# A change to a kernel

A Trainium2 kernel in Tile. Each change is traced through the code before it is run; then its result is given, and at the end why.

## The inputs

From the reference program:

~~~python
D_MODEL = 1024
BATCH = 1
SEQ = 128
DEPTH = 2
DEC_BATCH = 1
DEC_SEQ = 1024
PAST_LEN = 128
GRID_W = 64
N_MIXERS = 2
N_HYENA = (DEPTH + 1) // 2
N_ATTN = DEPTH // 2
N_HEADS = 8
HEAD_DIM = D_MODEL // (2 * N_HEADS)
V_DIM = 2 * HEAD_DIM
ROPE_THETA = 10000.0
ROT_FREQS = HEAD_DIM // 4
Q_BLOCK = 128
HYENA_ORDER = 2
SHORT_W = 3
EMB_BANDS = 16
EMB_DIM = 1 + 2 * EMB_BANDS
FILTER_HIDDEN = 64
DECAY_TARGET = 1e-2
DECAY_PCT_SHORT = 0.3
DECAY_PCT_LONG = 1.5
D_FF = 2816
EPS = 1e-6
kernel_name = "hyena_diffattn_prefix_dit_step"
_drawn_inputs = setup_inputs
def setup_inputs(seed: int = 0) -> dict:
    key = jax.random.key(seed)
    ks = iter(jax.random.split(key, 40))
    D = D_MODEL
    def nrm(shape, s):
        return jax.random.normal(next(ks), shape, jnp.float32) * s
    return {
        "x_prompt": nrm((BATCH, SEQ, D), 1.0),
        "x_sample": nrm((DEC_BATCH, DEC_SEQ, D), 1.0),
        "cache_k": nrm((DEC_BATCH, N_ATTN, N_HEADS, PAST_LEN, V_DIM), 1.0),
        "cache_v": nrm((DEC_BATCH, N_ATTN, N_HEADS, PAST_LEN, V_DIM), 1.0),
        "c": nrm((DEC_BATCH, D), 1.0),
        "c_ctx": nrm((D,), 1.0),
        "w_ada": nrm((DEPTH, D, 6 * D), 0.5 * D ** -0.5),
        "b_ada": nrm((DEPTH, 6 * D), 0.01),
        "norm_w": 1.0 + nrm((DEPTH, 4, D), 0.05),
        "hy_w_in": nrm((N_HYENA, D, 3 * D), D ** -0.5),
        "hy_b_in": nrm((N_HYENA, 3 * D), 0.01),
        "hy_w_short": nrm((N_HYENA, SHORT_W, 3 * D), SHORT_W ** -0.5),
        "hy_b_short": nrm((N_HYENA, 3 * D), 0.01),
        "hy_f_w1": nrm((N_HYENA, EMB_DIM, FILTER_HIDDEN), EMB_DIM ** -0.5),
        "hy_f_b1": nrm((N_HYENA, FILTER_HIDDEN), 0.1),
        "hy_f_freq": 1.0 + nrm((N_HYENA, FILTER_HIDDEN), 0.05),
        "hy_f_w2": nrm((N_HYENA, FILTER_HIDDEN, FILTER_HIDDEN), FILTER_HIDDEN ** -0.5),
        "hy_f_b2": nrm((N_HYENA, FILTER_HIDDEN), 0.1),
        "hy_f_w3": nrm((N_HYENA, FILTER_HIDDEN, 2 * D), FILTER_HIDDEN ** -0.5),
        "hy_d_bias": nrm((N_HYENA, D), 0.5),
        "hy_w_out": nrm((N_HYENA, D, D), D ** -0.5),
        "hy_b_out": nrm((N_HYENA, D), 0.01),
        "at_w_qkv": nrm((N_ATTN, D, 3 * D), D ** -0.5),
        "at_w_out": nrm((N_ATTN, D, D), D ** -0.5),
        "at_lambda_q1": nrm((N_ATTN, HEAD_DIM), 0.1),
        "at_lambda_k1": nrm((N_ATTN, HEAD_DIM), 0.1),
        "at_lambda_q2": nrm((N_ATTN, HEAD_DIM), 0.1),
        "at_lambda_k2": nrm((N_ATTN, HEAD_DIM), 0.1),
        "at_subln": 1.0 + nrm((N_ATTN, V_DIM), 0.05),
        "ffn_w_up": nrm((DEPTH, D, 2 * D_FF), D ** -0.5),
        "ffn_w_dw": nrm((DEPTH, 3, 2 * D_FF), 3 ** -0.5),
        "ffn_b_dw": nrm((DEPTH, 2 * D_FF), 0.01),
        "ffn_w_down": nrm((DEPTH, D_FF, D), D_FF ** -0.5),
    }
def setup_inputs(seed=0):
    import zlib
    import numpy as np
    out = dict(_drawn_inputs(seed))
    spreads = {}
    factors = {'cache_k': 2.743,
     'hy_b_in': 8.0,
     'hy_b_short': 7.797,
     'hy_f_freq': 3.536,
     'hy_b_out': 62.226,
     'at_lambda_q1': 8.0,
     'at_lambda_k1': 8.0,
     'at_subln': 17.127,
     'ffn_b_dw': 8.0}
    for name, (base, spread) in spreads.items():
        noise = np.random.default_rng([zlib.crc32(name.encode()), seed]).standard_normal(out[name].shape)
        drawn = base * np.exp(spread * noise) if base else spread * noise
        out[name] = __import__('jax').numpy.asarray(drawn.astype(out[name].dtype))
    for name, factor in factors.items():
        out[name] = (out[name] * factor).astype(out[name].dtype)
    return out
~~~

## The kernel

This version passes the check below. Parts that the changes do not touch are left out, as marked.

~~~python
import math
from contextlib import ExitStack
import numpy as np
import concourse.bass as bass
import concourse.tile as tile
from concourse import mybir
from concourse._compat import with_exitstack
F32 = mybir.dt.float32
F32R = mybir.dt.float32r
AF = mybir.ActivationFunctionType
ALU = mybir.AluOpType
AX = mybir.AxisListType
P = 128
D = 1024
KT = 8
# ... lines 16 to 26 left out
    for _ in gen:
        pass
@with_exitstack
def tile_step(ctx: ExitStack, tc: tile.TileContext, a: dict, stages=("hy", "ffn0", "attn", "ffn1")):
    nc = tc.nc
    pe, act, dve, pool, sync = nc.tensor, nc.scalar, nc.vector, nc.gpsimd, nc.sync
    cst = ctx.enter_context(tc.tile_pool(name="cst", bufs=1))
    sb = ctx.enter_context(tc.tile_pool(name="sb", bufs=1))
    psp = ctx.enter_context(tc.tile_pool(name="psp", bufs=1, space=bass.MemoryType.PSUM))
    banks = psp.tile([P, 8, 512], F32, name="banks")
    cnt = [0]
    def nm(s):
        cnt[0] += 1
        return f"{s}{cnt[0]}"
    def bt(shape, name="b", dtype=F32):
        return sb.tile([P] + list(shape), dtype, tag="b", bufs=23, name=nm(name))
    def st(shape, name="s", dtype=F32):
        return sb.tile([P] + list(shape), dtype, tag="s", bufs=10, name=nm(name))
    def ht(name="h"):
        return sb.tile([P, KT, 388], F32R, tag="h", bufs=6, name=nm(name))
    def sm(name="sm"):
        return sb.tile([P, 1], F32, tag="sm", bufs=24, name=nm(name))
    def et(shape, name="e", dtype=F32):
        return sb.tile([P] + list(shape), dtype, tag="e", bufs=4, name=nm(name))
    order = list(range(8))
    where = {}
    def ps(name="ps", pin=False):
        b = order.pop(0)
        t = banks[:, b, :]
        if pin:
            where[id(t)] = (b, t)
        else:
            order.append(b)
        return t
    def unpin(t):
        order.append(where.pop(id(t))[0])
    def f(ap):
        return ap.bitcast(F32)
    ident = cst.tile([P, P], F32, name="ident")
# ... lines 66 to 69 left out
    m_d = [[tc.dram_tile((4, D), F32, name=f"m_d{l}_{q}") for q in range(6)] for l in range(2)]
    def setup():
        sync.dma_start(ident, a["ident"])
        dve.memset(mhalf, -0.5)
        dve.memset(zero, 0.0)
    def split(hi, lo, src, dma=False):
        act.activation(hi, src, AF.Copy)
        if dma:
            act.activation(lo, f(hi), AF.Copy, scale=-1.0)
            pool.dma_start(lo, src, accum_op=ALU.add)
            return
        dve.tensor_tensor(out=lo, in0=src, in1=f(hi), op=ALU.subtract)
    def halves(src, mk, shape, dma=False):
        hi, lo = mk(shape, "hi", F32R), mk(shape, "lo", F32R)
        split(hi, lo, src, dma)
        return hi, lo
    class Pipe:
        def __init__(self, items):
            self.todo, self.live = iter(items), []
        def step(self, start=1):
            for g in list(self.live):
                if next(g, self) is self:
                    self.live.remove(g)
            for _ in range(start):
                g = next(self.todo, None)
                if g is not None:
                    next(g)
                    self.live.append(g)
        def drain(self, start=1):
            self.step(start)
            while self.live:
                self.step(start)
    sc4 = cst.tile([P, KT, 4], F32R, name="sc4")
    scf = cst.tile([P, KT, 2], F32, name="scf")
    def ada_setup():
# ... lines 105 to 117 stand in the diff
                w = raw.pop(0)
                if n - lead & 3 == 0:
                    acc = ps("ada", True)
                for k in range(4):
                    pe.matmul(acc[0:2, 256 * (i % 2):256 * (i % 2) + 256], scf[:, 4 * h + k, :], w[:, k, :],
                              start=h == 0 and k == 0, stop=h == 1 and k == 3)
                del w
                if n - lead & 3 == 3:
                    r = bt([512], "m2")[0:2]
                    act.activation(r, acc[0:2, :], AF.Copy)
                    unpin(acc)
                    turn.append((n, i // 2, r))
                while turn and (n >= turn[0][0] + late or n == n_ + lead - 1):
                    _, j, r = turn.pop(0)
                    for c in range(4):
# ... lines 133 to 151 stand in the diff
            box["b4"] = st([256], "b4")[0:4]
# ... lines 153 to 159 stand in the diff
            box["pt"] = ps("ada", True)
        pt = box["pt"]
        for k in range(4):
            for i, w in enumerate(ws):
                pe.matmul(pt[0:4, 0:256], sc4[:, 4 * h + k, :], w[:, k, :],
                          start=h == 0 and k == 0 and i == 0, stop=h == 1 and k == 3 and i == 1)
        del ws, w
        yield
        if h == 0:
            return
        m4 = st([256], "m4")[0:4]
# ... lines 171 to 182 stand in the diff
            sync.dma_start(cb[c], a["cond2"][c:c + 1, :].partition_broadcast(P))
        bc = st([6, KT], "bc")
        sync.dma_start(bc, a["b_adac"][l])
        todo = [(q, k) for q in qs for k in range(KT)]
        def load(n):
            q, k = todo[n]
            w = bt([D], "adaw")
            sync.dma_start(w, a["w_adat"][l, q, k])
            return w
# ... lines 192 to 196 left out
        for n, (q, k) in enumerate(todo):
# ... lines 198 to 205 left out
            if k == KT - 1:
                dve.tensor_tensor(out=mcol[:, q], in0=mcol[:, q], in1=bc[:, q].unsqueeze(2).to_broadcast([P, KT, 2]),
                                  op=ALU.add)
            yield
    def ab_from(l, which, mcol):
        ab = sb.tile([P, 2, 2, KT], F32, tag="ab", bufs=2, name=nm("ab"))
        wn = st([KT], "abw")
        sync.dma_start(wn, a["nwc"][l, which])
        dve.tensor_copy(ab.rearrange("p q c k -> p q k c"), mcol[:, 3 * which:3 * which + 2])
        for c in range(2):
            dve.scalar_tensor_tensor(out=ab[:, 1, c, :], in0=ab[:, 1, c, :], scalar=1.0, in1=wn,
                                     op0=ALU.add, op1=ALU.mult)
        return ab
    def gate_rows(l, q, mcol):
        pt = ps("gT")
        for c in range(2):
            pe.transpose(pt[0:KT, P * c:P * c + P], mcol[:, q, :, c], ident)
        r = st([2, P], "gr")[0:KT]
        act.activation(r, pt[0:KT, 0:2 * P].rearrange("k (c p) -> k c p", c=2), AF.Copy)
        pool.dma_start(m_d[l][q][0:2].rearrange("c (k p) -> k c p", p=P), r)
    def make_g(l, which, halves=False):
        wp = bt([D], "wp")
        sync.dma_start(wp, a["norm_w"][l, 2 * which + 1:2 * which + 2, :].partition_broadcast(P))
        gs = []
        for c in range(2):
            g = bt([D], "G")
            src = m_d[l][3 * which + 2]
            sync.dma_start(g, src[c:c + 1, :].partition_broadcast(P))
            if halves:
                g2 = bt([D], "g2")
                sync.dma_start(g2, src[c + 2:c + 3, :].partition_broadcast(P))
                dve.tensor_tensor(out=g, in0=g, in1=g2, op=ALU.add)
            dve.scalar_tensor_tensor(out=g, in0=g, scalar=32.0, in1=wp, op0=ALU.mult, op1=ALU.mult)
            gs.append(g)
        return gs
    def inv_norm(ss, more):
        v = sm("v")
        if more is None:
            pool.tensor_scalar(v, ss, D * EPS, None, ALU.add)
        else:
            pool.tensor_scalar(v, ss, more, D * EPS, ALU.add, ALU.add)
# ... lines 247 to 251 left out
    def get_h(hs, c):
        if c not in hs:
            hi, lo = ht("hi"), ht("lo")
            hs[c] = (hi, lo)
# ... lines 256 to 269 left out
    def prenorm(T, x, ab, hs, halo=True):
        kind = 0 if T == 0 else 1
        xn = center(x)
        del x
        yield
        h = bt([KT, P], "hh")
        for half in range(2):
            pt = ps("tr")
            for i in range(4):
                k = 4 * half + i
                pe.transpose(pt[:, i * P:(i + 1) * P], xn[:, k * P:(k + 1) * P], ident)
            for i in range(4):
                k = 4 * half + i
                act.activation(h[:, k, :], pt[:, i * P:(i + 1) * P], AF.Identity,
                               bias=ab[:, 0, kind, k:k + 1], scale=ab[:, 1, kind, k:k + 1])
            if half == 0:
                yield
        c, i = divmod(T, 3)
        hi, lo = get_h(hs, c)
        o = HOFF[c][i]
        dve.tensor_copy(hi[:, :, o:o + P], h)
        dve.tensor_tensor(out=lo[:, :, o:o + P], in0=h, in1=f(hi[:, :, o:o + P]), op=ALU.subtract)
        if halo and T in HALO:
            c2, j, col = HALO[T]
            for s, d in zip((hi, lo), get_h(hs, c2)):
                dve.tensor_copy(d[:, :, col:col + 1], f(s[:, :, o + j:o + j + 1]))
        yield
    def load_x(T, src=None):
# ... lines 298 to 300 left out
    def postnorm(T, x, acc, gs, out=None):
# ... lines 302 to 314 left out
    def advance(queue, n=1):
# ... lines 316 to 331 left out
    def ffn(l, hs, gs, nxt, queue, extra=iter(()), late=(), after=None):
        steps = [(c, s) for c in range(3) for s in range(NJ)]
        NG = len(steps)
        raw, spl, hid, accs = {}, {}, {}, {}
# ... lines 336 to 343 left out
        def split_w(g, i):
            if g < NG:
                spl[g, i] = halves(raw.pop((g, i)), bt, [KT, P])
# ... lines 347 to 357 left out
        def conv(g, i, pt):
# ... lines 359 to 389 left out
        def tail(c):
# ... lines 391 to 415 left out
        def main():
            ahead.step()
            for g in range(NG):
                c, s = steps[g]
                load(g + 1)
                if g == NG - 1 and after:
                    after.step(1)
                pg = up(g, 0)
                cg = conv(g, 0, pg)
                split_w(g + 1, 0)
                pv = up(g, 1)
                if s == NJ - 1:
                    hs.pop(c)
                cv = conv(g, 1, pv)
                split_w(g + 1, 1)
                gate_val(g, cg, cv)
                if g:
                    down(g - 1)
                if s == 0 and g:
                    tail(c - 1)
                else:
                    advance(queue, 2 if len(queue) > 3 else 1)
                    next(extra, None)
                    if g % 8 == 5:
                        next(extra, None)
                    if late and ab_a:
                        queue.append(late.pop(0))
                split_w(g, 2)
            run(extra)
            queue.extend(late)
            advance(queue, -1)
            if after:
                after.step()
            down(NG - 1)
            tail(2)
        ahead = Ahead(begin, lambda: split_w(0, 0), lambda: split_w(0, 1))
        return Stage(ahead, main)
    C8 = math.sqrt(0.5)
    ADD, SUB, MUL = ALU.add, ALU.subtract, ALU.mult
    def tt(out, x, y, op):
        dve.tensor_tensor(out=out, in0=x, in1=y, op=op)
# ... lines 457 to 463 left out
    def pair(t, i, u, v, j):
# ... lines 465 to 517 left out
    def hyena():
        hs = {}
# ... lines 520 to 593 left out
        class Filter:
# ... lines 595 to 602 left out
            def split(self):
                self.wh = halves(self.w3[:, 0:2 * P], st, [2 * P])
# ... lines 605 to 672 left out
        class Conv:
            def __init__(self, j, filt, d):
# ... lines 675 to 679 left out
                tt(self.v.rearrange("p r t -> p t r"), x1, v, MUL)
                tt(self.vp, d[1][:, 0:P], d[2][:, 0:P], MUL)
            def turn(self, room):
                self.u = bt([8, P], "uT")
                for g in range(2):
                    pt = ps("ut")
                    for i in range(4):
                        pe.transpose(pt[:, i * P:(i + 1) * P], self.v[:, 4 * g + i, :], ident)
                    act.activation(self.u[:, 4 * g:4 * g + 4, :], pt.rearrange("p (r n) -> p r n", r=4), AF.Copy)
                pt = ps("utp") if room is None else room
                pe.transpose(pt[:, P:2 * P], self.vp, ident)
                self.uq = st([P], "uTp")
                act.activation(self.uq, pt[:, P:2 * P], AF.Copy)
                self.v = self.vp = None
            def base(self):
                ab = [cplx("uA"), cplx("uB")]
                for g in range(4):
                    pt = ps("uf")
# ... lines 698 to 702 left out
                    act.activation(ab[g // 2][:, 2 * (g % 2):2 * (g % 2) + 2],
                                   pt.rearrange("p (r c n) -> p r c n", r=2, c=2), AF.Copy)
                pt = ps("ufp")
                for c in range(2):
                    pe.matmul(pt[:, P * c:P * c + P], mats[5][:, c], self.uq, start=True, stop=True)
                self.up = st([1, 2, P], "up")
# ... lines 709 to 711 left out
                self.gen = fwd8(ab[0], ab.pop(), self.eo)
            def spread(self):
                next(self.gen, None)
            def mul(self, half):
                cmul(self.eo[half], self.filt.out[half])
                if half:
                    cmul(self.up, self.filt.kp)
                    self.filt = None
            def gather(self, half):
# ... lines 721 to 724 left out
                next(self.gen, None)
            def back(self):
                self.y = bt([8, P], "yT")
                for g in range(2):
                    pt = ps("yt")
                    for i in range(4):
                        r = 4 * g + i
                        t, q = ZPOS[r]
                        for c in range(2):
                            pe.matmul(pt[:, i * P:(i + 1) * P], mats[3 + c][:, r, :], self.z[t][:, q, c],
                                      start=c == 0, stop=c == 1)
                    act.activation(self.y[:, 4 * g:4 * g + 4, :], pt.rearrange("p (r n) -> p r n", r=4), AF.Copy)
                pt = ps("ytp")
                for c in range(2):
                    pe.matmul(pt[:, 0:P], mats[5][:, 3 + c], self.up[:, 0, c], start=c == 0, stop=c == 1)
                self.yp = st([P], "yTp")
                act.activation(self.yp, pt[:, 0:P], AF.Copy)
                self.z = self.up = self.gen = None
            def unturn(self):
                self.pts = []
                for g in range(2):
                    pt = ps("yb", True)
                    for i in range(4):
                        pe.transpose(pt[:, i * P:(i + 1) * P], self.y[:, 4 * g + i, :], ident)
                    self.pts.append(pt)
                pt = ps("ybp", True)
                pe.transpose(pt[:, 0:P], self.yp, ident)
# ... lines 752 to 777 stand in the diff
        def load_w(i):
            if i < NW:
                j, i3 = divmod(i, 3)
                raw[i] = bt([KT, P], "wr")
                sync.dma_start(raw[i], a["hy_in"][PARTS[i3] * KT + j])
        def split_w(i):
            if i < NW:
                spl[i] = halves(raw.pop(i), bt, [KT, P], i > 2)
        def group(i, c):
            n = NCOL[c]
            wh, wl = spl[i]
            hh, hl = hs[c]
            pt = ps("in", True)
# ... lines 791 to 795 left out
        def short(i, c, pt, dst):
# ... lines 797 to 806 left out
            dve.scalar_tensor_tensor(out=o, in0=pt[:, 0:m], scalar=w[:, 1:2], in1=o, op0=MUL, op1=ADD)
            dve.scalar_tensor_tensor(out=o, in0=pt[:, 2:2 + m], scalar=w[:, 3:4], in1=o, op0=MUL, op1=ADD)
            unpin(pt)
        FIRST = ((0, 0), (1, 0), (2, 0), (0, 1), (1, 1), (0, 2), (1, 2), (2, 1), (2, 2))
        def main(filt, pipe, starts, between, tail):
            prev = conv = old = None
            for j in range(KT):
                last = j == KT - 1
                d, new, done, nf = {}, None, [0] * 3, None
                for s in range(9):
                    i3, c = FIRST[s] if j == 0 else divmod(s, 3)
                    i = 3 * j + i3
                    if i3 not in d:
                        d[i3] = et([1 + D + P], "cb")
                    pt = group(i, c)
                    done[i3] += 1
                    if done[i3] == 3:
                        spl.pop(i)
                    if prev is not None:
                        short(*prev)
                    prev = (i, c, pt, d[i3])
                    if j == 0:
                        if s in (3, 7):
                            load_w(3 if s == 3 else 4)
                        if s == 6:
                            split_w(3)
                    elif c == 1:
                        split_w(i + 1)
                    elif c == 2:
                        load_w(i + 2)
                    pipe.step(starts(j, s))
                    if s == (7 if j == 0 else 6):
                        new = Conv(j, filt, {0: d[2], 1: d[0], 2: d[1]})
                        d[0] = d[1] = None
# ... lines 841 to 848 stand in the diff
                        if not last:
                            nf.mlp(0)
                        if conv:
                            conv.unturn()
                    if s == 0 and old:
                        old.gate()
                        old = None
                    if s < 2:
                        filt.taps(s)
                        if s == 0:
                            filt.mlp(1)
                        if conv:
                            conv.spread()
                    elif s < 4 and conv:
                        conv.mul(s - 2)
                    elif s < 6 and conv:
                        conv.gather(s - 4)
                    if last:
                        if s in (6, 7):
                            filt.spread(s - 6)
                        if s == 8:
                            conv.gate()
                            new.spread()
                    else:
                        if s in (7, 8):
                            filt.spread(s - 7)
# ... lines 875 to 877 left out
                        if s == 7:
                            nf.split()
                    between(j, s)
                old, conv, filt = conv, new, nf
            short(*prev)
            del prev, pt, d, old, new
            hs.clear()
            return tail(conv, pipe, mats)
        return hs, consts, load_mats, filter_mlp, Filter, load_w, split_w, main, yx_d
    LAM_INIT = 0.8 - 0.6 * math.exp(-0.3)
    NKS = D + P
    def attention(hs):
# ... lines 890 to 902 left out
        def consts():
# ... lines 904 to 907 left out
            tt(lt[:, 0:4:2], lt[:, 0:4:2], lt[:, 1:4:2], MUL)
            r2 = sb.tile([P, 2], F32, tag="r2", bufs=1, name=nm("r2"))
# ... lines 910 to 915 left out
            dve.tensor_scalar(subl, subl, (1.0 - LAM_INIT) * math.sqrt(P), None, MUL)
            dve.memset(epsc, P * EPS)
        ORDER = [(p, j) for j in range(KT - 2) for p in (0, 1, 2)]
        ORDER = ORDER[:-1] + [(p, j) for j in (KT - 2, KT - 1) for p in (0, 1)] + [(2, j) for j in range(KT - 3, KT)]
        raw, spl = {}, {}
        def load_w(i):
            if i < len(ORDER):
                p, j = ORDER[i]
                raw[i] = bt([KT, P], "wr")
                sync.dma_start(raw[i], a["at_qkv"][p * KT + j])
        def split_w(i):
            if i < len(ORDER):
                spl[i] = halves(raw.pop(i), bt, [KT, P])
        def finish(i, d):
# ... lines 930 to 981 left out
        def project(queue):
            last = len(ORDER)
# ... lines 984 to 988 left out
            pend, out, done = [], {}, [0] * last
# ... lines 990 to 1043 left out
        ahead = Ahead(lambda: (load_w(0), load_w(1)), lambda: (split_w(0), split_w(1)))
# ... lines 1045 to 1066 left out
        class Unit:
# ... lines 1068 to 1073 left out
            def score(self, m, bs):
                Q, Kh, Kl = heads[self.j][0:3]
                q0 = P * self.t
# ... lines 1077 to 1144 left out
        def attend(hook):
# ... lines 1146 to 1152 left out
            done = []
            def at(i):
                return units[i] if 0 <= i < n else None
            for i in range(n + 3):
                u, p, v, w = at(i), at(i - 1), at(i - 2), at(i - 3)
                few = v is None or v.t == 0 or v.j == KT - 1 and len(done) > 2
# ... lines 1159 to 1174 left out
                if few and done:
                    flush(done[:3])
                    done = done[3:]
# ... lines 1178 to 1194 left out
                if few and done:
                    flush(done[:3])
                    done = done[3:]
# ... lines 1198 to 1202 left out
                if v:
                    v.value(2)
                    if v.t == NT - 1:
                        heads.pop(v.j)
                if few:
                    while done:
                        flush(done[:3])
                        done = done[3:]
                if w:
                    done.append(w)
# ... lines 1213 to 1215 left out
            flush(done)
            order.extend((6, 7))
        return Stage(ahead, project), attend, lambda T: ot_d[T]
    def row_bias(src):
        b1, b2, bo = et([D], "bo1"), et([D], "bo2", F32R), et([D], "bo", F32R)
        o1, one2 = st([P], "one1"), st([P], "one2", F32R)
        dve.memset(o1[0:2], 1.0)
        dve.tensor_copy(one2[0:2], o1[0:2])
        sync.dma_start(b1[0:2], src.partition_broadcast(2))
        dve.tensor_copy(b2[0:2], b1[0:2])
        tt(b1[0:2], b1[0:2], f(b2[0:2]), SUB)
        dve.tensor_copy(bo[0:2], b1[0:2])
        dve.tensor_copy(bo[0:1], f(b2[0:1]))
        return one2[0:2], bo[0:2]
    class OutProj:
# ... lines 1231 to 1250 stand in the diff
                sync.dma_start(t[:, 0:self.nk], self.fetch(T))
                self.raw["y", T] = t
        def split_y(self, T):
            if T < NT:
                src = self.raw.pop(("y", T))[:, 0:self.nk]
                if self.nk < KT and T < 3:
                    if T == 0:
                        self.yroom = self.slots()
                    self.y[T] = [t[:, D * T:D * T + P * self.nk].rearrange("p (k n) -> p k n", n=P) for t in self.yroom]
                    split(*self.y[T], src)
                else:
                    self.y[T] = halves(src, bt, [self.nk, P])
        def load_bias(self):
            if self.bsrc is not None:
                self.bias = row_bias(self.bsrc)
        def mm(self, T, ks):
            if T not in self.acc:
                self.acc[T] = [ps("yo", True) for _ in range(2)]
            acc = self.acc[T]
            for k in ks:
                hi, lo = (t[:, k] for t in self.y[T]) if k < self.nk else (t[T] for t in self.rest)
                wh, wl = self.w[k]
                end = k == KT - 1
                for n, (s_, w_) in enumerate(((hi, wh), (hi, wl), (lo, wh))):
                    for h in range(2):
                        pe.matmul(acc[h], s_, w_[:, 512 * h:512 * h + 512], start=k == 0 and n == 0,
                                  stop=end and self.bias is None and n == 2)
                if end:
                    if self.bias is not None:
                        for h in range(2):
                            pe.matmul(acc[h], self.bias[0], self.bias[1][:, 512 * h:512 * h + 512],
                                      start=False, stop=True)
                    self.y.pop(T)
                if T == NT - 1:
                    self.w.pop(k)
# ... lines 1286 to 1292 stand in the diff
                        after.step(1)
                    self.mm(T, range(k, 3))
                    if ("y", T + 2) not in self.raw:
                        self.load_y(T + 2)
                    x = load_x(T, None if self.src is None else self.src[T])
                if ready is not None:
                    run(ready)
                if T < NT:
                    self.mm(T, range(max(k, 3), KT))
                if T == 2:
                    self.yroom = None
                if T == NT - 1:
                    after.step()
                if T + 1 < NT and T + 1 not in self.y and ("y", T + 1) in self.raw:
                    self.split_y(T + 1)
                if post is not None:
                    Tp, xp = post
                    acc = self.acc.pop(Tp)
                    run(postnorm(Tp, xp, acc, gs))
                    for t in acc:
                        unpin(t)
                    pre[Tp] = nxt(Tp, xp)
                    next(pre[Tp])
                post = (T, x)
            self.room = self.rest = None
            queue.extend(pre[T] for T in sorted(pre))
# ... lines 1319 to 1323 left out
    def prelude():
        hs, consts, load_mats, filter_mlp, Filter, load_w, split_w, main, yx_d = hyena()
        filt = Filter(0)
        cols = ada_cols(0, (0, 1), 6, 3)
        mlp = filter_mlp()
        xs, xn = {}, {}
        for n in range(16 + 6):
            adac, v = next(cols)
            if n == 0:
                next(mlp)
            if n in (6, 8, 13, 14, 16):
                next(mlp, None)
            if n == 3:
# ... lines 1337 to 1343 stand in the diff
                xs[T] = load_x(T, a["x9"][T])
            if n in (13, 15, 17, 18):
                T = (13, 15, 17, 18).index(n)
                xn[T] = center(xs.pop(T))
            if n == 15:
                load_w(0)
                filt.load()
            if n == 16:
                const = consts()
                next(const)
# ... lines 1354 to 1356 left out
            if n in (17, 19):
                load_w((n - 15) // 2)
        split_w(0)
        filt.split()
        load_mats()
        o, o2 = HOFF[0][0], HOFF[0][1]
        p0 = [ps("tr") for _ in range(2)]
        for k in range(KT):
            pe.transpose(p0[k // 4][:, k % 4 * P:k % 4 * P + P], xn[0][:, k * P:k * P + P], ident)
        p1 = [ps("tr") for _ in range(4)]
        for k in range(KT):
            for T in (1, 2):
                q = 2 * P * (k % 2) + P * (T - 1)
                pe.transpose(p1[k // 2][:, q:q + P], xn[T][:, k * P:k * P + P], ident)
        ab = next(ab)
        unpin(adac)
        h0, h1, h3 = bt([KT, P], "hh"), [bt([4, 2 * P], "hh") for _ in range(2)], bt([KT, P], "hh")
        for k in range(KT):
            act.activation(h1[k // 4][:, k % 4], p1[k // 2][:, 2 * P * (k % 2):2 * P * (k % 2) + 2 * P], AF.Identity,
                           bias=ab[:, 0, 1, k:k + 1], scale=ab[:, 1, 1, k:k + 1])
            dve.tensor_scalar(h0[:, k], p0[k // 4][:, k % 4 * P:k % 4 * P + P], ab[:, 1, 0, k:k + 1],
                              ab[:, 0, 0, k:k + 1], ALU.mult, ALU.add)
        p3 = [ps("tr") for _ in range(2)]
        for k in range(KT):
            pe.transpose(p3[k // 4][:, k % 4 * P:k % 4 * P + P], xn[3][:, k * P:k * P + P], ident)
        for k in range(KT):
            act.activation(h3[:, k], p3[k // 4][:, k % 4 * P:k % 4 * P + P], AF.Identity,
                           bias=ab[:, 0, 1, k:k + 1], scale=ab[:, 1, 1, k:k + 1])
# ... lines 1385 to 1394 left out
        split_w(1)
        next(const, None)
        place(hi1, lo1, slice(0, KT), HOFF[1][0], P, h3)
        filt.mlp(0)
        pre = {}
        for T in range(4, NT):
            pre[T] = prenorm(T, xs.pop(T) if T in xs else load_x(T, a["x9"][T]), ab, hs)
        for T in (4, 5):
            next(pre[T])
        del xn, h0, h1, h3, hi, lo, hi1, lo1, p0, p1, p3, v, adac
        def between(j, s):
            if j == 0 and s < 4:
                if s < 3:
                    next(pre[s + 6])
                for T in ((4,), (5, 6), (7,), (8,))[s]:
# ... lines 1410 to 1477 stand in the diff
        yield from ada_rows(0, (5,), mcol[0])
        gate_rows(0, 5, mcol[0])
        yield
        g_f[:] = make_g(0, 1)
        yield
        yield from ada_rows(1, range(2), mcol[1])
        ab_a.append(ab_from(1, 0, mcol[1]))
        yield from ada_rows(1, range(2, 6), mcol[1])
# ... lines 1486 to 1491 left out
    def later(T, x):
        if x is None:
            x = load_x(T)
            yield
        yield from prenorm(T, x, ab_a[0], hs1, False)
    queue, late, hs, hs1, hs2 = [], [], {}, {}, {}
    with tc.manual_schedule():
        setup()
        ada_setup()
        op, gs, ab = prelude()
        if "ffn0" not in stages:
            op.go(gs, test, queue, (KT - 1, KT - 1), Ahead())
            return
# ... lines 1505 to 1511 stand in the diff
        gs = []
        U = KT * NT
        def hook(i):
            n = i - U + 24
            if n in (0, 2, 4, 5, 9):
                op.load_w((0, 2, 4, 5, 9).index(n))
            if n in (2, 4, 7, 10, 12):
                op.split_w((2, 4, 7, 10, 12).index(n))
            if n == 14:
                gs[:] = make_g(1, 0)
            if 17 <= n < 20:
                op.load_w(n - 12)
            if 20 <= n < 23:
                op.split_w(n - 15)
            if n in (22, 23):
                op.load_y(n - 22)
            if n in (25, 26):
                op.split_y(n - 25)
            if n == 26:
                op.mm(0, range(KT))
        attend(hook)
        ab = ab_from(1, 1, mcol[1])
        op.go(gs, lambda T, x: prenorm(T, x, ab, hs2), queue, (KT,), f1.ahead)
        f1.main()
        advance(queue, -1)
def layout(inp):
# ... lines 1538 to 1551 left out
    r["ident"] = np.eye(P, dtype=np.float32)
# ... lines 1553 to 1626 left out
~~~

## The check

Each version is built for the chip and then run in the instruction-level simulator with its race detector on. The run must end, and the outputs must be finite and agree with the reference within bounds. A version can fail by a data race, a semaphore race, a deadlock, NaN or inf, wrong values, a read of memory that it has not written, or a refusal by the build. The simulator fills memory that was never written with NaN and refuses most reads of bytes that still belong to an earlier tile. Tile gives a tile its slot at its first write; tiles of one tag take their slots in the order in which the code first writes them, while other ready work may be reordered; a deadlock over slots is found when the kernel is built.

## Change 1, to the kernel above

~~~diff
--- before.py
+++ after.py
@@ -105,13 +105,13 @@
         sync.dma_start(scf, a["cond"])
         act.activation(scf, scf, AF.Silu)
         split(sc4[:, :, 0:2], sc4[:, :, 2:4], scf)
-    def ada_cols(l, qs, lead, late):
+    def ada_cols(l, qs, lead, late, mk=bt):
         pt = ps("adac", True)
         v = pt[:, 0:2 * len(qs) * KT].rearrange("p (n c) -> p n c", c=2)
         raw, turn, n_ = [], [], 8 * len(qs)
         for n in range(n_ + lead):
             if n < n_:
-                raw.append(bt([4, 256], "adac"))
+                raw.append(mk([4, 256], "adac"))
                 sync.dma_start(raw[-1], a["w_ada"][l, 4 * qs[0] + n // 2, :, 4 * (n % 2):4 * (n % 2) + 4, :])
             if n >= lead:
                 i, h = divmod(n - lead, 2)
@@ -133,19 +133,21 @@
                         pe.transpose(v[:, 4 * j + c, :], r[:, P * c:P * c + P], ident[0:2, 0:2])
                     del r
             yield pt, v.rearrange("p (q k) c -> p q k c", k=KT)
-    def ab_cols(l, which, v):
-        ab = sb.tile([P, 2, 2, KT], F32, tag="ab", bufs=2, name=nm("ab"))
+    def new_ab():
+        return sb.tile([P, 2, 2, KT], F32, tag="ab", bufs=2, name=nm("ab"))
+    def ab_cols(l, which, ab, q0, v):
         wn, bc = st([KT], "abw"), st([6, KT], "bc")
         sync.dma_start(wn, a["nwc"][l, which])
         sync.dma_start(bc, a["b_adac"][l])
         yield
-        dve.tensor_tensor(out=ab.rearrange("p q c k -> p q k c"), in0=v,
-                          in1=bc[:, 3 * which:3 * which + 2].unsqueeze(3).to_broadcast([P, 2, KT, 2]), op=ALU.add)
+        dve.tensor_tensor(out=ab[:, q0:2].rearrange("p q c k -> p q k c"), in0=v,
+                          in1=bc[:, 3 * which + q0:3 * which + 2].unsqueeze(3).to_broadcast([P, 2 - q0, KT, 2]),
+                          op=ALU.add)
         for c in range(2):
             dve.scalar_tensor_tensor(out=ab[:, 1, c, :], in0=ab[:, 1, c, :], scalar=1.0, in1=wn,
                                      op0=ALU.add, op1=ALU.mult)
         yield ab
-    def ada_item(l, n, h, box, lead):
+    def ada_item(l, n, h, box, lead, ab):
         raw = bt([4, 256], "adar")
         sync.dma_start(raw, a["w_ada"][l, n, :, 4 * h:4 * h + 4, :])
         if h == 0:
@@ -153,7 +155,7 @@
             sync.dma_start(box["b4"], a["b_ada4"][l, :, n * 256:(n + 1) * 256])
         for _ in range(lead):
             yield
-        ws = halves(raw, bt, [4, 256])
+        ws = halves(raw, bt, [4, 256], True)
         del raw
         yield
         if h == 0:
@@ -171,12 +173,23 @@
         dve.tensor_tensor(out=m4, in0=pt[0:4, 0:256], in1=box.pop("b4"), op=ALU.add)
         unpin(box.pop("pt"))
         q, r = divmod(n, 4)
-        pool.dma_start(m_d[l][q][:, 256 * r:256 * r + 256], m4)
-    def ada_items(l, q, lead):
-        for r in range(4):
-            box = {}
-            for h in range(2):
-                yield ada_item(l, 4 * q + r, h, box, lead)
+        if q % 3 == 2:
+            pool.dma_start(m_d[l][q][:, 256 * r:256 * r + 256], m4)
+            return
+        yield
+        pt = ps("adaT")
+        for i in range(2):
+            pe.transpose(pt[:, 4 * i:4 * i + 4], m4[:, P * i:P * i + P], ident[0:4, 0:4])
+        m = st([2, 4], "mT")
+        dve.tensor_copy(m, pt[:, 0:8].rearrange("p (i c) -> p i c", i=2))
+        dve.tensor_tensor(out=ab[:, q % 3, :, 2 * r:2 * r + 2].rearrange("p c k -> p k c"),
+                          in0=m[:, :, 0:2], in1=m[:, :, 2:4], op=ALU.add)
+    def ada_items(l, qs, lead, ab):
+        for q in qs:
+            for r in range(4):
+                box = {}
+                for h in range(2):
+                    yield ada_item(l, 4 * q + r, h, box, lead, ab)
     def ada_rows(l, qs, mcol):
         cb = [bt([D], "cb") for _ in range(2)]
         for c in range(2):
@@ -752,26 +765,32 @@
                 self.pts.append(pt)
                 self.y = self.yp = None
             def gate(self):
-                x0s, x0b = self.x0[:, 0:P], self.x0[:, P + 1:]
                 yx, yxp = bt([D], "yx"), st([P], "yxp")
                 yv = yx.rearrange("p (t r) -> p r t", r=8)
-                xb = x0b.rearrange("p (t r) -> p r t", r=8)
+                xb = self.x0[:, P + 1:].rearrange("p (t r) -> p r t", r=8)
                 for g in range(2):
                     tt(yv[:, 4 * g:4 * g + 4, :], self.pts[g].rearrange("p (r t) -> p r t", r=4),
                        xb[:, 4 * g:4 * g + 4, :], MUL)
-                tt(yxp, self.pts[2][:, 0:P], x0s, MUL)
-                if self.j == KT - 1:
-                    self.yx = (yx, yxp)
-                    for t in self.pts:
-                        unpin(t)
-                    self.pts = self.x0 = None
-                    return
+                tt(yxp, self.pts[2][:, 0:P], self.x0[:, 0:P], MUL)
                 pool.dma_start(yx_d[1:NT, :, self.j, :].rearrange("t p n -> p t n"),
                                yx.rearrange("p (t n) -> p t n", t=8))
                 pool.dma_start(yx_d[0, :, self.j, :], yxp)
                 for t in self.pts:
                     unpin(t)
                 self.pts = self.x0 = None
+            def finish(self):
+                self.yx = yx, yxp = bt([D], "yx"), st([P], "yxp")
+                yv = yx.rearrange("p (t r) -> p r t", r=8)
+                xb = self.x0[:, P + 1:].rearrange("p (t r) -> p r t", r=8)
+                for g in range(2):
+                    pt = ps("yb")
+                    for i in range(4):
+                        pe.transpose(pt[:, i * P:(i + 1) * P], self.y[:, 4 * g + i, :], ident)
+                    tt(yv[:, 4 * g:4 * g + 4, :], pt.rearrange("p (r t) -> p r t", r=4), xb[:, 4 * g:4 * g + 4, :], MUL)
+                pt = ps("ybp")
+                pe.transpose(pt[:, 0:P], self.yp, ident)
+                tt(yxp, pt[:, 0:P], self.x0[:, 0:P], MUL)
+                self.y = self.yp = self.x0 = None
         PARTS = (1, 2, 0)
         NW = 3 * KT
         raw, spl = {}, {}
@@ -841,8 +860,10 @@
                     if 2 <= s < 6:
                         filt.base(s - 2)
                     if s == (6 if last else 7):
+                        if conv and last:
+                            conv.back()
                         new.turn(None)
-                        if conv:
+                        if conv and not last:
                             conv.back()
                     elif s == (7 if last else 8):
                         new.base()
@@ -1231,20 +1252,24 @@
         def __init__(self, wname, fetch, nk, bsrc, src):
             self.wname, self.fetch, self.nk, self.bsrc, self.src = wname, fetch, nk, bsrc, src
             self.bias = self.rest = None
+            self.dma = bsrc is not None
             self.raw, self.w, self.y, self.acc = {}, {}, {}, {}
         def slots(self):
             return [sb.tile([P, 3104], F32R, tag="h", bufs=6, name=nm("wo")) for _ in range(2)]
-        def load_w(self, k):
-            self.raw[k] = bt([D], "wor")
+        def load_w(self, k, pair=None):
+            if pair is None:
+                self.raw[k] = bt([D], "wor")
+            else:
+                self.raw[k] = f(pair[k % 2][:, D * (k // 2 - 1):D * (k // 2)])
             sync.dma_start(self.raw[k], a[self.wname][k])
         def split_w(self, k):
             if k < 5:
-                self.w[k] = halves(self.raw.pop(k), bt, [D])
+                self.w[k] = halves(self.raw.pop(k), bt, [D], self.dma)
             else:
                 if k == 5:
                     self.room = self.slots()
                 self.w[k] = [t[:, D * (k - 5):D * (k - 4)] for t in self.room]
-                split(*self.w[k], self.raw.pop(k))
+                split(*self.w[k], self.raw.pop(k), self.dma)
         def load_y(self, T):
             if T < NT:
                 t = bt([KT, P], "yt")
@@ -1286,7 +1311,8 @@
         def go(self, gs, nxt, queue, done, after):
             pre, post = {}, None
             for T in range(NT + 1):
-                ready = pre.pop(T - 2, None) if T < 6 else None
+                lag = 3 if len(done) > 2 else 2
+                ready = pre.pop(T - lag, None) if T < 4 + lag else None
                 if T < NT:
                     k = done[T] if T < len(done) else 0
                     if T == NT - 1:
@@ -1337,7 +1363,7 @@
                 hi, lo = get_h(hs, 0)
                 hi1, lo1 = get_h(hs, 1)
             if n == 4:
-                ab = ab_cols(0, 0, v)
+                ab = ab_cols(0, 0, new_ab(), 0, v)
                 next(ab)
             if n in (9, 11, 13, 15):
                 T = (n - 9) // 2
@@ -1410,68 +1436,77 @@
                     run(pre[T])
                 if s == 0:
                     split_w(2)
-        pipe = Pipe(ada_items(0, 2, 2))
+            if j == KT - 1:
+                if s == 6:
+                    op.load_w(0)
+                    op.load_w(1)
+                if s == 7:
+                    op.split_w(0)
+                    cols(3)
+                if s == 8:
+                    op.load_y(0)
+                    op.split_w(1)
+        ab1 = new_ab()
+        pipe = Pipe(ada_items(0, (2, 3), 2, ab1))
         op = OutProj("hy_out", lambda T: yx_d[T], KT - 1, a["hy_b_out"], a["x9"])
-        cols1 = ada_cols(0, (3, 4), 2, 2)
+        cols1 = ada_cols(0, (4,), 3, 2, et)
+        def cols(n):
+            for _ in range(n):
+                out = next(cols1)
+            return out
         def tail(conv, pipe, mats):
             del mats[0:3]
+            pair = op.slots()
+            op.load_w(2, pair)
+            op.load_w(3, pair)
             pipe.drain(2)
-            def cols(n):
-                for _ in range(n):
-                    out = next(cols1)
-                return out
-            op.load_w(0)
-            op.load_w(1)
-            op.load_y(0)
-            adac, v = cols(5)
-            ab1 = ab_cols(0, 1, v)
-            op.split_w(0)
+            adac, v = cols(3)
             op.split_y(0)
-            op.split_w(1)
-            next(ab1)
             conv.spread()
-            op.load_w(2)
-            op.load_w(3)
+            op.split_w(2)
+            op.load_w(4, pair)
+            cols(1)
             op.mm(0, (0, 1))
-            cols(4)
-            op.split_w(2)
+            done = ab_cols(0, 1, ab1, 1, v)
+            next(done)
             op.split_w(3)
+            op.load_w(5, pair)
+            op.load_y(1)
             conv.mul(0)
-            op.load_w(4)
-            op.load_w(5)
-            op.mm(0, (2, 3))
+            op.split_w(4)
+            op.load_w(6, pair)
             cols(3)
             conv.mul(1)
-            op.split_w(4)
+            op.split_y(1)
             op.split_w(5)
-            op.load_y(1)
-            op.load_w(6)
-            op.load_w(7)
-            op.mm(0, (4, 5))
-            cols(3)
+            op.load_w(7, pair)
+            op.load_y(2)
+            op.mm(0, (2,))
             conv.gather(0)
-            op.split_y(1)
+            op.mm(0, (3,))
             op.split_w(6)
-            op.load_y(2)
-            op.mm(1, range(6))
-            cols(3)
+            op.split_w(7)
+            cols(1)
+            op.mm(0, (4,))
+            op.mm(1, range(3))
+            op.split_y(2)
             conv.gather(1)
-            op.mm(0, (6,))
-            op.mm(1, (6,))
-            ab1 = next(ab1)
+            next(done)
             unpin(adac)
             mats[:] = [None] * 3 + mats
             conv.back()
             op.load_bias()
-            op.split_w(7)
+            op.mm(1, (3, 4))
+            op.mm(0, (5, 6))
             mats.clear()
-            conv.unturn()
-            conv.gate()
+            conv.finish()
+            op.mm(1, (5, 6))
+            op.mm(2, range(7))
             ys, yp = halves(conv.yx[0], bt, [D]), halves(conv.yx[1], st, [P])
             conv.yx = None
             op.rest = [[q] + [t[:, P * i:P * i + P] for i in range(8)] for q, t in zip(yp, ys)]
             return op, make_g(0, 0, True), ab1
-        return main(filt, pipe, lambda j, s: 1 if s == 5 else 0, between, tail)
+        return main(filt, pipe, lambda j, s: 1 if s in ((1, 2) if j == KT - 1 else (4, 5)) else 0, between, tail)
     mcol = [sb.tile([P, 6, KT, 2], F32, tag=f"mcol{l}", bufs=1, name=nm("mcol")) for l in range(2)]
     ab_a, g_f = [], []
     def extra0():
@@ -1505,7 +1540,7 @@
         project, attend, fetch = attention(hs1)
         f0 = ffn(0, hs, g_f, later, queue, extra0(), late, project)
         f1 = ffn(1, hs2, g_f, None, queue, extra1())
-        op.go(gs, lambda T, x: prenorm(T, x, ab, hs), queue, (KT - 1, KT - 1), f0.ahead)
+        op.go(gs, lambda T, x: prenorm(T, x, ab, hs), queue, (KT - 1, KT - 1, KT - 1), f0.ahead)
         f0.main()
         project.main(queue)
         op = OutProj("at_out", fetch, KT, None, None)
~~~

### Trace

1. Hunks in order.
- `ada_cols` gains `mk=bt`, so the raw column weights can go to tag "e".
- `new_ab` and `ab_cols(..., ab, q0, v)` write only `ab[:, q0:2]` from PSUM.
- `ada_item` splits with the accumulating DMA. For q=3 it transposes `m4` (tag "s") through an unpinned bank `adaT` into `ab`. `ada_items` takes a list of q.
- `Conv.gate` loses its last-j branch. `finish` is new and uses unpinned banks.
- `conv.back()` precedes `new.turn` at j=7, s=6.
- `OutProj.load_w` can put raws in tag "h". Its splits use DMA for hy_out.
- `go` has lag 3 when `len(done) > 2`.
- `between`, the pipe starts and `tail` are rescheduled. `go` receives three done entries.

2. `ada_cols(0, (4,), 3, 2, et)`: n_=8, so it has 11 trips. The calls are 3 (s=7), then 3, 1, 3, 1 in the tail, 11 in all. `acc` is pinned at n=3 and unpinned at n=6, pinned at n=7 and unpinned at n=10. `turn` empties at n=8 and at n=10. The second `next(done)` comes after all eleven, so `v` is complete. `4*qs[0]+n//2` gives 16..19, which is q=4.

3. `ab` shapes. `ab[:, 1:2]` becomes [P,1,8,2], `v` is [P,1,8,2], and `bc[:, 4:5]` broadcasts to [P,1,8,2]. For q=3 the column 256r+128i gives k=2r+i, matching `2 * r:2 * r + 2`. The rows of m4 are hi c0, hi c1, lo c0, lo c1, and `m[:, :, 0:2] + m[:, :, 2:4]` sums them. `make_g` with halves sums rows c and c+2 by the same convention, so the bias layout in `b_ada4` serves both. The VectorE `tensor_copy` has one PSUM input, and the add reads SBUF only. Both halves of `ab1` are written before `prenorm` uses it.

4. Pipe. There are 16 items: j=0..6 start at s=4,5 and j=7 starts at s=1,2, making 16. In j=7 the h=1 item started at s=2 splits at s=4, multiplies at s=5, forms m4 and unpins at s=6, and transposes at s=7. For j<7, h=1 multiplies at s=8 and unpins at the next s=0. Nothing is lost, and `pipe.drain(2)` finds no more to start.

5. PSUM pins: can `order.pop(0)` meet an empty list? At j<7, s=8: one "in", one ada, two "kh", three "yb" make 7. At the next s=0 the group takes the last bank, making 8, before `short` unpins. At j=7, s=7: one "in", three from `unturn`, `adac` make 5; s=8 makes 6, then `gate` returns three. In the tail: adac, acc and `mm(0)` make 4. `mm(1)` comes after n=10, so 5. `mm(2)` comes after `unpin(adac)`, so 6. Two banks stay in rotation in the tail.

6. Tag "e", four slots. At j=7, s=7, conv.x0 and d[2] are live and `cols(3)` asks for three more, so five. The third DMA waits for conv.x0, which `conv.gate()` at s=8 releases. Does the gate need anything behind that DMA on the sync queue? It reads the `unturn` banks and x0, and writes `yx`. The "b" tiles ahead of `yx` are the hi and lo of `split_w(0)`, whose raw was loaded at s=6. No cycle. At n=3 the fourth raw waits for raw 0, whose matmuls depend only on older loads. `load_bias` takes three "e" tiles beside the last x0, giving 4.

7. Tag "h", six slots of 3104 elements. `hs.clear()` precedes the tail. `pair` takes 2, `yroom` 2, `room` 2. Indices in pair are k//2-1 = 0..2, ending at 3072, so the three raws are disjoint. In `go` chunk 0 needs two at T=3, after `pair` died with `tail`. `self.yroom = None` falls at T=2 after `mm(2)` popped y[2]. `ready` runs up to pre[3] as before (T<7), so chunk 2 still waits for `room` where it did.

8. DRAM order. `op.load_y(0)` at s=8 reads columns j=0..6. The last store, j=6, is issued by `conv.gate()` earlier in the same s=8 trip, and the loads of T=1,2 come later. Tile's dependency tracking gives the wait between the Pool DMA and the sync DMA. The Trainium skill's DMA page demands the completion semaphore there, and Tile emits it.

9. Accumulating DMA. `split(..., self.dma)` writes lo = -hi on ScalarE, then adds src by a Pool DMA. The page allows accumulation and the cast only from GpSimd, and that is the queue used. Each element is named once, and both matmul and raw reuse are ordered by tracked accesses. Raw in `pair` is read as F32 through `f(...)`, written by the sync DMA under the same view.

10. `go` at T=0: `if ("y", T + 2) not in self.raw: self.load_y(T + 2)`. The tail now runs `split_y(2)`, which pops ("y", 2). So T=0 loads y[2] again into a "b" tile. At T=1 `T + 1 not in self.y` is false, so the tile is never popped and stays in `op.raw` until `op` is rebound after `f0.main()`. Values are unaffected, and the "b" slot frees when that load, the tile's only access, is done.

11. "b" count in `go` at T=3: w 10, `ys` 2, gs 2, y3 2, raw y4 and y5 2, pre[0] and pre[1], totalling 20. The `hh` of pre[0] is the 21st. Its activation finds a slot among the 23; y3 is freed by `mm(3, 3..7)`. Those matmuls sit behind the transposes in the PE queue, the second transposes go to another rotating bank, and the accumulators are pinned already. Nothing on PE waits for `hh`. T=4 to 6 repeat this. At T=8: 14+2+3 = 19 plus the ffn's first loads, which w pops relieve.

12. ffn 0: `load`, `tail` and `extra0` bodies are partly left out, so the total cannot be formed. The tail itself is lighter in "b" than before, since w raws sit in `pair` and column weights in "e". At j=7 the extra tiles use room left by the ended hyena weight stream (`NW` reached).

13. `finish`: `self.y` and `self.yp` are set by `conv.back()` just before, and x0 is still held. Both products take one PSUM and one SBUF operand. `conv.yx` is filled before `halves`. `conv.back()` at j=7, s=6 follows `gather(1)` at s=5 and precedes `unturn` at s=7.

14. Weighing: values, banks and "h" and "e" slots close. The riskiest new access is the three-deep "e" load at j=7, closed by `conv.gate()` releasing x0. The remaining doubt is the stray y[2] tile and lag 3 pressing on the 23 "b" slots, which could give a slot deadlock in unseen lines. The printed lines show no cycle, so a pass is forecast.

Verdict before the run: it passes the check (chance of passing: 64 in 100).

### Result

The version passed the check.

## Why change 1 passed

A near version produced NaN or inf:

~~~text
NonfiniteError: yx_d_110 has 16384 nan elements, 14.285714285714285%
~~~

From that version to this one:

~~~diff
--- before.py
+++ after.py
@@ -1443,7 +1443,7 @@
                 if s == 7:
                     op.split_w(0)
-                    op.load_y(0)
                     cols(3)
                 if s == 8:
+                    op.load_y(0)
                     op.split_w(1)
         ab1 = new_ab()
@@ -1466,4 +1466,5 @@
             op.split_w(2)
             op.load_w(4, pair)
+            cols(1)
             op.mm(0, (0, 1))
             done = ab_cols(0, 1, ab1, 1, v)
@@ -1473,5 +1474,4 @@
             op.load_y(1)
             conv.mul(0)
-            cols(1)
             op.split_w(4)
             op.load_w(6, pair)
~~~

The easiest break is the first read of the hyena product from DRAM. `op.load_y(0)` fetches `yx_d[0]`, seven column blocks, j = 0 to 6. In the last trip (j = 7) `conv` is the Conv of j = 6. Its only store of `yx_d[0, :, self.j, :]` is in `conv.gate()`, called at s = 8. `main` calls `between(j, s)` after that, so `op.load_y(0)` under `if s == 8:` is traced after the store. Tile can then order the sync-queue load behind the Pool-queue store, as the DMA page's completion-semaphore rule requires.

The near version called `op.load_y(0)` at s = 7, one trip before that gate, so no write of block 6 preceded the read in the code. The message fits: 16384 = 128 × 128 is one block, and 16384 / 114688 is one seventh, 14.2857%. By the code it is block 6, the only one of the seven with no store before that read; the message gives only the count. The other difference, the place of one `cols(1)` in `tail`, touches neither `yx_d` nor its load. Block 7 never passes through DRAM: `finish` keeps it in `self.yx` and `op.rest` supplies it.

The deciding rule is Tile's: dependencies follow the order in which accesses are traced, so a read placed before its write gets no wait. The stores of j = 0 to 5 precede either placement. Chip behaviour is not run.

The trace in hindsight. The forecast was right. Step 8 decided it: it placed the j = 6 store before the load in the s = 8 trip, exactly what the near version breaks. Step 14 ranked the "e" load as riskiest and did not mention this read. The recounts hold: 11 column trips, 16 pipe items, and five "e" tiles at s = 7 (two live, three requested). Steps 11 and 12 rested partly on left-out bodies (`postnorm`, `load`, `extra0`). The pass settles the doubt about a slot deadlock for this build. The stray reload of y[2] in step 10 is, by the printed lines, in the passing version too and harmless to values.

To carry over. When a load of a DRAM scratch tensor is moved earlier into a pipelined loop, find the trip that issues the last store of each block it reads, and check that the callback making the load runs after that store in code order.
